# A change to a kernel

A Trainium2 kernel in Tile for eight cores. Each change is traced through the code before it is run; then its result is given, and at the end why.

## The inputs

From the reference program:

~~~python
D_MODEL = 1024
BATCH = 1
SEQ = 1024
DEPTH = 2
DEC_BATCH = 1
DEC_SEQ = 2048
PAST_LEN = 128
N_EVEN = (DEPTH + 1) // 2
N_ODD = DEPTH // 2
EPS = 1e-6
F32 = jnp.float32
S5_WIDTH = D_MODEL // 2
S5_GROUP = 16
S5_GROUPS = S5_WIDTH // S5_GROUP
S5_STATE = 64
DT_MIN = 1e-3
DT_MAX = 1e-1
RW_WIDTH = D_MODEL // 2
RW_HEAD = 64
RW_HEADS = RW_WIDTH // RW_HEAD
RW_LORA_W = 64
RW_LORA_A = 64
RW_LN_EPS = 64e-5
RW_SHIFTED = 3 * RW_WIDTH + RW_LORA_W + RW_LORA_A
EVEN_IN = 2 * S5_WIDTH + RW_SHIFTED + RW_WIDTH
EVEN_MIX = S5_WIDTH + RW_WIDTH
AT_HEADS = 16
AT_KV_HEADS = 4
AT_GROUP = AT_HEADS // AT_KV_HEADS
AT_HEAD_DIM = D_MODEL // AT_HEADS
AT_WINDOW = 128
AT_BLOCK = 128
AT_WIDTH = AT_HEADS * AT_HEAD_DIM
AT_KV_WIDTH = AT_KV_HEADS * AT_HEAD_DIM
ODD_IN = 2 * AT_WIDTH + 2 * AT_KV_WIDTH
NEG_INF = -1e30
kernel_name = "hybrid_s5_rwkv7_swa_encoder"
~~~

The reference program's inputs, by name, type and shape, before any split over the cores:

~~~text
x_prompt: bfloat16 [1, 1024, 1024]
x_sample: bfloat16 [1, 2048, 1024]
ev_norm: bfloat16 [1, 1024]
ev_w_in: bfloat16 [1, 1024, 3200]
s5_a_re: bfloat16 [1, 2, 32, 64]
s5_a_im: bfloat16 [1, 2, 32, 64]
s5_log_dt: bfloat16 [1, 2, 32]
s5_b_re: bfloat16 [1, 2, 32, 64, 16]
s5_b_im: bfloat16 [1, 2, 32, 64, 16]
s5_c_re: bfloat16 [1, 2, 32, 16, 64]
s5_c_im: bfloat16 [1, 2, 32, 16, 64]
s5_d: bfloat16 [1, 512]
s5_glu_w: bfloat16 [1, 512, 512]
s5_glu_b: bfloat16 [1, 512]
rw_mu: bfloat16 [1, 1664]
rw_w0: bfloat16 [1, 2, 512]
rw_w_up: bfloat16 [1, 2, 64, 512]
rw_a0: bfloat16 [1, 512]
rw_a_up: bfloat16 [1, 64, 512]
rw_k_k: bfloat16 [1, 512]
rw_k_a: bfloat16 [1, 512]
rw_r_k: bfloat16 [1, 8, 64]
rw_ln_g: bfloat16 [1, 512]
rw_ln_b: bfloat16 [1, 512]
ev_w_out: bfloat16 [1, 1024, 1024]
od_norm: bfloat16 [1, 1024]
od_w_in: bfloat16 [1, 1024, 2560]
at_q_norm: bfloat16 [1, 64]
at_k_norm: bfloat16 [1, 64]
at_sink: bfloat16 [1, 16]
od_w_out: bfloat16 [1, 1024, 1024]
~~~

## The kernel

This version passes the check below. Parts that the changes do not touch are left out, as marked.

~~~python
import math
import ml_dtypes
import numpy as np
import concourse.bass as bass
import concourse.tile as tile
from concourse import mybir
F16 = mybir.dt.float16
BF = mybir.dt.bfloat16
F32 = mybir.dt.float32
AF = mybir.ActivationFunctionType
OP = mybir.AluOpType
AX = mybir.AxisListType
RG = [list(range(8))]
# ... lines 14 to 37 left out
def _host_consts():
# ... lines 39 to 55 left out
    nm = np.zeros((128, 6, 2, 64), np.float32)
    r = sp
    for l, b in enumerate((1, 2, 4, 8, 16, 32)):
        pair = (r // (2 * b)) == (q // (2 * b))
        lo = pair & ((r // b) % 2 == 1) & ((q // b) % 2 == 0)
# ... lines 61 to 64 left out
    c["eye8"] = np.tile((sp == q).astype(np.float16)[:, None, :], (1, 8, 1))
# ... lines 66 to 70 left out
    pb = np.concatenate([np.arange(32)[::-1], np.arange(64)[::-1]])
# ... lines 72 to 90 left out
    sl = 2.0 ** (-8.0 * np.arange(1, 17) / 16)
    c["isl"] = np.tile((1 / sl)[None], (128, 1)).astype(np.float32)
    return c
SLOPES = [float(np.exp2(np.float32(-8.0 * h / 16))) for h in range(1, 17)]
def kernel(tc, ins, outs):
    nc = tc.nc
    pid = nc.partition_id()
    PE, V, S, G, Y = nc.tensor, nc.vector, nc.scalar, nc.gpsimd, nc.sync
    hc = _host_consts()
# ... lines 100 to 109 stand in the diff
            t = pc.tile(list(a.shape), dt, name="c_" + name)
            idx = tuple(slice(None) for _ in a.shape)
            Y.dma_start(out=t[idx], in_=d[idx])
            return t
        ident = const("ident")
        pa = tc.sbuf_pool(name="pa", bufs=1, side="right")
        esA = ExitStack()
        pa = esA.enter_context(pa)
# ... lines 118 to 239 stand in the diff
        TOEP = p5.tile([128, 4, 4, 512], F16, name="TOEP")
        ROT = p5.tile([128, 4, 4, 96], F32, name="ROT")
        DEC = p5.tile([128, 4, 96], F32, name="DEC")
        sel = const("sel")
        identb = pc.tile([128, 128], BF, name="identb")
        V.tensor_copy(identb[:], ident[:])
        def s5_setup():
            def T(shape, dt=F32, name="s5t"):
                return pa.tile(shape, dt, name=name)
# ... lines 249 to 255 left out
            for d in range(2):
                Y.dma_start(out=ld[d * 64:d * 64 + 64], in_=ins["s5_log_dt"][0, d].partition_broadcast(64))
# ... lines 258 to 260 left out
            for j, n in enumerate(("re", "im")):
                Y.dma_start(out=ar0[:, j], in_=ins["s5_a_" + n][0].rearrange("d g n -> g d n"))
                Y.dma_start(out=cr0[:, j], in_=ins["s5_c_" + n][0].rearrange("d g c n -> (g c) d n"))
                for d in range(2):
# ... lines 265 to 270 stand in the diff
            for j in range(2):
                tp = bank([128, 128], BF)
                PE.transpose(tp[:, 0:4], ar0[:, j].rearrange("g d n -> g (d n)"), identb[0:4, 0:4])
                PE.transpose(tp[:, 64:128], cr0[:, j].rearrange("g d n -> g (d n)"), identb[0:64, 0:64])
                V.tensor_copy(A[:, j], tp[:, 0:4])
                V.tensor_copy(C[:, j].rearrange("p g c -> p (g c)"), tp[:, 64:128])
# ... lines 277 to 353 left out
            def cm(out, pw1, v1, pw2, v2, op, n, eng):
                def pb(t):
                    return t.unsqueeze(2).to_broadcast([128, n, 16])
                def vb(t):
                    return t.unsqueeze(1).to_broadcast([128, n, 16])
                m1 = pa.tile([128, 34, 16], F32, name="m1", tag="m1" + eng, bufs=1)
                m2 = pa.tile([128, 34, 16], F32, name="m2", tag="m2" + eng, bufs=1)
                e = V if eng == "v" else G
                e.tensor_tensor(m1[:, 0:n], pb(pw1), vb(v1), OP.mult)
# ... lines 363 to 369 stand in the diff
                cm(WB[:, 1, g], P2[:, 0, g], BB[:, 1, g], P2[:, 1, g], BB[:, 0, g], OP.add, 32, e)
            for ri in range(2):
                for gh in range(2):
                    tp = bank([128, 2, 4, 128], F16)
                    for g in range(2):
                        for a in range(4):
                            PE.transpose(tp[:, g, a], WB[:, ri, gh * 2 + g, a * 8:a * 8 + 8].rearrange("p s c -> p (s c)"), ident[:])
                    (S.copy if gh else V.tensor_copy)(WST[:, ri, gh * 2:gh * 2 + 2], tp[:])
# ... lines 378 to 380 left out
            for g in range(4):
                kb = []
                for d in range(2):
                    h = slice(d * 64, d * 64 + 64)
                    o = 2 if d else 0
                    b = bank([16, 32, 16])
                    for ri in range(2):
                        PE.matmul(b[:], lhsT=BH[h, ri, g], rhs=CL[h, ri, g, o:o + 32], start=(ri == 0), stop=(ri == 1))
                    kb.append(b)
                V.tensor_tensor(dd[:, g], dd[:, g], kb[0][:, 0], OP.add)
                V.tensor_tensor(KR[:, g, 31], dd[:, g], kb[1][:, 31], OP.add)
                S.copy(KR[:, g, 0:31], kb[1][:, 0:31])
                V.tensor_copy(KR[:, g, 32:63], kb[0][:, 1:32])
            for i in range(8):
# ... lines 395 to 401 stand in the diff
                for k in range(8):
                    PE.matmul(pb[:], lhsT=hT[:, k, i * 128:(i + 1) * 128], rhs=wZ[j][:, k], start=(k == 0), stop=(k == 7))
                th = pw.tile([128, 512], F32, name="zth")
                S.activation(th[:], pb[:], AF.Tanh, scale=0.5)
                V.tensor_scalar(th[:], th[:], 0.5, 0.5, OP.mult, OP.add)
                V.tensor_tensor(zs[:, i, j], pb[:], th[:], OP.mult)
        esA.close()
        pg = es.enter_context(tc.sbuf_pool(name="pg", bufs=1, side="right", reuse_waits="tile"))
        wglu = pg.tile([128, 4, 512], BF, name="wglu")
        Y.dma_start(out=wglu[:], in_=ins["s5_glu_w"][0].rearrange("(c p) n -> p c n", p=128))
        bglu = pg.tile([1, 512], BF, name="bglu")
        Y.dma_start(out=bglu[:], in_=ins["s5_glu_b"][0].unsqueeze(0))
# ... lines 414 to 421 stand in the diff
        EM = pr.tile([128, NCH], F32, name="EM")
        YL = pr.tile([128, 24, 64], F16, name="YL")
        BV = pr.tile([128, 24, 64], F16, name="BV")
        SST = pr.tile([128, NCH, 64], F16, name="SST")
        YB = pr.tile([128, 24, 64], F16, name="YB")
        phalf = pr.tile([128, 8], F32, name="phalf")
# ... lines 428 to 432 left out
        def group(seq, t0):
# ... lines 434 to 436 left out
            xb = [bufs[b][seq] for b in range(3)]
            def win(b, tl, w, n=128):
                o = PADL + (t0 + tl) * 128 + w
                return xb[b][:, o:o + n]
            cp = bank([128, 512])
            for j, w in enumerate((0, -1, 1)):
                PE.matmul(cp[:], lhsT=dg[:, 2, min(j, 1)], rhs=win(2, 0, w, 512), start=(j == 0), stop=(j == 2))
# ... lines 444 to 449 stand in the diff
                pb = bank([128, 4, 2, 64])
                for tl in range(4):
# ... lines 452 to 458 stand in the diff
                for tl in range(2):
                    q = hf * 2 + tl
                    PE.matmul(pb[:, tl], lhsT=twla[:, q * 128:(q + 1) * 128], rhs=wl[:], start=True, stop=False)
                    PE.matmul(pb[:, tl], lhsT=ones[:], rhs=bl[:], start=False, stop=True)
# ... lines 463 to 468 stand in the diff
                PE.matmul(ex[:, :, d], lhsT=cum[:, 2 * d], rhs=sa[:, :, d * 64:(d + 1) * 64], start=True, stop=True)
                PE.matmul(ic[:, :, d], lhsT=cum[:, 2 * d + 1], rhs=sa[:, :, d * 64:(d + 1) * 64], start=True, stop=True)
            md = bank([128, 8])
            for tl in range(4):
                PE.matmul(md[:, 2 * tl:2 * tl + 2], lhsT=sa[:, tl, 0:128], rhs=half[:], start=True, stop=True)
            S.activation(EM[:, c0:c0 + 8], md[:], AF.Exp, scale=-C0)
            EA = pt.tile([128, 4, 2, 64], F32, name="EA", bufs=1)
            ER = pt.tile([128, 4, 2, 64], F32, name="ER", bufs=1)
            EB = pt.tile([128, 4, 2, 64], F32, name="EB", bufs=1)
# ... lines 478 to 483 stand in the diff
            t2 = pt.tile([128, 4, 64], F16, name="t2")
            kr = pt.tile([128, 4, 64], F16, name="kr")
            bb = pt.tile([128, 4, 64], F16, name="bb")
            st = pt.tile([128, 4, 4], F32, name="st")
            V.tensor_tensor(kk[:], k, chv(0), OP.mult)
            G.tensor_tensor(t1[:], kk[:], kk[:], OP.mult)
            V.tensor_reduce(st[:, 0], t1[:], AX.X, OP.add)
            G.tensor_scalar(st[:, 0], st[:, 0], 1e-24, None, OP.max)
            G.tensor_tensor(st[:, 1], st[:, 0], phalf[:, 0:4], OP.pow)
            V.tensor_tensor(kk[:], kk[:], st[:, 1].unsqueeze(2).to_broadcast([128, 4, 64]), OP.mult)
            V.tensor_tensor(t2[:], a, chv(1), OP.mult)
            V.tensor_tensor(t2[:], t2[:], chv(5), OP.add)
            V.tensor_tensor(kr[:], k, t2[:], OP.mult)
            V.tensor_tensor(bb[:], kk[:], a, OP.mult)
            rr = pt.tile([128, 4, 64], F32, name="rr", tag="t1", bufs=1)
            G.tensor_tensor(rr[:], r, chv(4), OP.mult)
# ... lines 500 to 505 stand in the diff
            ka = pt.tile([128, 4, 2, 64], BF, name="ka")
            def bc(q):
                return q.unsqueeze(2).to_broadcast([128, 4, 2, 64])
            for d in range(2):
                V.tensor_tensor(AM[:, :, d, 0], kk[:], EA[:, :, d], OP.mult)
                V.tensor_tensor(be[:, :, d], bb[:], EB[:, :, d], OP.mult)
                V.tensor_tensor(ka[:, :, d], kr[:], EB[:, :, d], OP.mult)
# ... lines 513 to 518 stand in the diff
                for tl in range(2):
                    q = hf * 2 + tl
# ... lines 521 to 526 stand in the diff
                    gb = bank([128, 2, 2, 2, 64])
                    dr = slice(d * 64, d * 64 + 64)
                    for tl in range(2):
                        q = hf * 2 + tl
                        for p in range(2):
                            pp = slice(p * 64, p * 64 + 64)
                            for j in range(2):
                                PE.matmul(gb[pp, tl, j], lhsT=FT[dr, q, j, pp], rhs=FT[dr, q, 2:4, pp], start=True, stop=True)
# ... lines 535 to 540 stand in the diff
            Yt = pt.tile([128, 4, 2, 64], F16, name="Yt", tag="Yt", bufs=3)
            t3 = pt.tile([128, 4, 2, 64], F16, name="t3", tag="Pn")
            for d in range(2):
# ... lines 544 to 549 stand in the diff
                for q, d, p in quad:
# ... lines 551 to 556 stand in the diff
                    for n, (q, d, p) in enumerate(quad):
                        PE.matmul(xp[p, q, d], lhsT=Yt[p, q, d], rhs=Pn[p, q, d], start=False, stop=(n == 15), skip_group_check=True)
                    X2 = pt.tile([128, 4, 2, 64], F16, name="X", tag="X", bufs=3)
                    S.copy(X2[:], xp[:])
                yp = bank([128, 4, 2, 64])
                PE.matmul(yp[:], lhsT=ident[:], rhs=Yt[:], start=True, stop=False, skip_group_check=True)
                for n, (q, d, p) in enumerate(quad):
                    PE.matmul(yp[p, q, d], lhsT=Pn[p, q, d], rhs=Yt[p, q, d], start=False, stop=(n == 15), skip_group_check=True)
# ... lines 565 to 574 stand in the diff
                for q, d, p in quad:
                    if q // 2 == hf:
                        PE.matmul(zp[p, q - 2 * hf, d], lhsT=Yt[p, q, d], rhs=AM[p, q, d], start=True, stop=True)
                if hf:
# ... lines 579 to 584 stand in the diff
                PE.matmul(mq[:, :, 0], lhsT=ident[:], rhs=eye8[:, 0:4], start=True, stop=False, skip_group_check=True)
                PE.matmul(mq[:, :, 1], lhsT=identb[:], rhs=FT[:, :, 3, pp], start=False, stop=False, skip_group_check=True)
                for q in range(4):
                    for d in range(2):
                        dr = slice(d * 64, d * 64 + 64)
# ... lines 590 to 592 left out
                V.tensor_tensor(MQ[:, c0 + p:c0 + 8:2].rearrange("p q a n -> p q (a n)"), mq[:].rearrange("p q a n -> p q (a n)"),
                                emv.unsqueeze(2).to_broadcast([128, 4, 128]), OP.mult)
                ncp = bank([128, 4, 64])
                for q in range(4):
                    for d in range(2):
                        dr = slice(d * 64, d * 64 + 64)
# ... lines 599 to 604 stand in the diff
                    pp = slice(p * 64, p * 64 + 64)
                    for d in range(2):
                        PE.matmul(yl[pp, q], lhsT=GT[pp, d, q, 1, 1], rhs=v[pp, q], start=(d == 0), stop=False)
                        PE.matmul(yl[pp, q], lhsT=GT[pp, d, q, 0, 1], rhs=nWU[pp, q, d, 1], start=False, stop=(d == 1))
            S.copy(YL[:, g0:g0 + 4], yl[:])
        def chain_init(seq):
            lo, n = (0, 16) if seq == 0 else (16, 32)
            G.memset(SST[0:64, lo], 0.0)
            G.memset(SST[64:128, lo + n - 1], 0.0)
        def chain(seq, steps):
            lo, n = (0, 16) if seq == 0 else (16, 32)
# ... lines 616 to 627 stand in the diff
                    c = 2 * (g0 + q) + p
# ... lines 629 to 644 stand in the diff
            V.tensor_tensor(YB[:, g0:g0 + n], y[:], BV[:, g0:g0 + n], OP.add)
        UU = pr.tile([128, 4, 4, 96], F16, name="UU")
        HIN = pr.tile([128, 2, 4, 96], F16, name="HIN")
        YA0 = pr.tile([96, 4, 512], F16, name="YA0")
        YAg = pr.tile([96, 32, 64], F16, name="YAg")
        def s5_main():
            for g in range(4):
                ub = bank([128, 384])
                for sq in range(2):
                    J = (32, 64)[sq]
                    o = ub[:, 0:128] if sq == 0 else ub[:, 128:384]
                    uvw = bufs[1][sq][0:64, PADL:PADL + LEN[sq]].rearrange("p (j a s) -> p a j s", a=4, s=8)
# ... lines 657 to 662 stand in the diff
                for g in range(4):
                    for a in range(4):
                        PE.matmul(b[:, g], lhsT=WST[:, ri, g, 3 - a], rhs=UU[:, g, a], start=(a == 0), stop=(a == 3))
# ... lines 666 to 671 stand in the diff
            G.tensor_tensor(T[1][:], si[:], ROT[:, 1], OP.mult)
            G.tensor_tensor(T[0][:], T[0][:], T[1][:], OP.add)
# ... lines 674 to 679 stand in the diff
            for src, dst in ((T[0], sr), (T[2], si)):
                for h, rev in ((slice(0, 64), 0), (slice(64, 128), 1)):
                    V.tensor_tensor_scan(fl(dst, h, rev), fl(DEC, h, rev), fl(src, h, rev), 0.0, OP.mult, OP.add)
            G.tensor_tensor(T[0][:], sr[:], ROT[:, 2], OP.mult)
# ... lines 684 to 694 stand in the diff
                    PE.matmul(b[:], lhsT=UU[:, g, a], rhs=TOEP[:, g, 3 - a], start=(a == 0), stop=False)
# ... lines 696 to 726 stand in the diff
            inc = 0
            for j in range(2):
                inc += cc.remote_dma_broadcast_einops(ybr[:, 1 + j], YB[:, 8 + j:24:2], remote_sem=cc.sems[1], rearrange="R t S c -> S t R c")
            cc.wait_inc(cc.sems[1], inc, acquire=[ybr[:, 1:3]])
        if DBG:
            DBG.dump("YB", YB[:])
            DBG.dump("YAg", YAg[:])
        esR.close()
        esX.close()
        pd = es.enter_context(tc.sbuf_pool(name="pd", bufs=1, reuse_waits="tile"))
        p2 = es.enter_context(tc.sbuf_pool(name="p2", bufs=2, reuse_waits="tile"))
        wo1 = pd.tile([128, 8, 1024], BF, name="wo1")
        Y.dma_start(out=wo1[:], in_=ins["ev_w_out"][0].rearrange("(c p) n -> p c n", p=128))
# ... lines 740 to 749 left out
        S.dma_start(out=wo2[:], in_=ins["od_w_out"][0].rearrange("(c p) n -> p c n", p=128))
        g2 = pd.tile([128, 1024], BF, name="g2")
        Y.dma_start(out=g2[:], in_=ins["od_norm"][0].partition_broadcast(128))
        qkb = pd.tile([128, 2, 64], BF, name="qkb")
        Y.dma_start(out=qkb[:, 0], in_=ins["at_q_norm"][0].partition_broadcast(128))
        Y.dma_start(out=qkb[:, 1], in_=ins["at_k_norm"][0].partition_broadcast(128))
        skb = pd.tile([128, 16], BF, name="skb")
        Y.dma_start(out=skb[:], in_=ins["at_sink"][0].partition_broadcast(128))
        nd = pd.tile([128, 3, 384], BF, name="nd")
        Y.dma_start(out=nd[:], in_=nc.inline_tensor(hc["nd"], name="hc_nd")[bass.ds(pid, 1)].rearrange("o p i k -> p (o i) k"))
        isl = pd.tile([128, 16], F32, name="isl")
        Y.dma_start(out=isl[:], in_=nc.inline_tensor(hc["isl"], name="hc_isl")[:, :])
        x2 = pd.tile([128, 3, 1024], BF, name="x2")
        Y.dma_start(out=x2[:, 0], in_=ins["x_prompt"][0])
        Y.dma_start(out=x2[:, 1:3], in_=ins["x_sample"][0].rearrange("(j p) d -> p j d", p=128))
# ... lines 765 to 771 left out
        for i in range(3):
            yaf = yar[:, i].rearrange("p r c -> p (r c)")
            tp = bank([128, 4, 128], F16)
# ... lines 775 to 778 left out
            gb = bank([128, 512])
# ... lines 780 to 790 left out
        for i in range(3):
            V.tensor_tensor(mix[:, i, 1], ybr[:, i].rearrange("p r c -> p (r c)"), zs[:, i, 1], OP.mult)
            tp = bank([128, 8, 128], F16)
# ... lines 794 to 799 left out
            for j in range(2):
                ob = bank([128, 512])
# ... lines 802 to 808 left out
        kvall = nc.dram_tensor("kvall", [8, 128, 1536], F16)
# ... lines 810 to 835 left out
        with tc.collective(replica_groups=RG, shared_outs=[kvall[:, :, :]], sems=1) as cc:
            inc = cc.remote_dma_broadcast_einops(kvall[:, :, :].rearrange("r p n -> p r n"), kv[:].rearrange("p i a n -> p (i a n)"), remote_sem=cc.sems[0], repeat="R p f -> S p R f")
            cc.wait_inc(cc.sems[0], inc, acquire=[kvall[:, :, :]])
        for i in range(3):
            for j in range(2):
# ... lines 841 to 845 left out
                tp = bank([128, 4, 128], F16)
# ... lines 847 to 861 left out
        for n, blk in enumerate(blocks):
# ... lines 863 to 865 left out
            tp = bank([128, 4, 128], F16)
            for h in range(4):
                PE.transpose(tp[:, h], kd[:, h].rearrange("p u n -> p (u n)"), ident[:])
            V.tensor_copy(kT[:, :, n], tp[:])
        yo = pd.tile([128, 3, 1024], BF, name="yo")
        yall = [pd.tile([128, 8, 1024], BF, name="yall%d" % i, tag=("wo1", "w2q", "w2z")[i]) for i in range(3)]
        for i in range(3):
            b0 = (0, 3, 4)[i]
# ... lines 874 to 896 stand in the diff
            V.tensor_tensor(den[:], den[:], es_[:], OP.add)
            V.reciprocal(den[:], den[:])
            og = p2.tile([128, 1024], F16, name="og")
            for j in range(2):
                of = p2.tile([128, 8, 64], F32, name="of")
                V.tensor_tensor(of[:], ob[j][:], den[:, j * 8:j * 8 + 8].unsqueeze(2).to_broadcast([128, 8, 64]), OP.mult)
                G.tensor_tensor(og[:, j * 512:(j + 1) * 512], of[:].rearrange("p h n -> p (h n)"), sz[:, i, j * 512:(j + 1) * 512], OP.mult)
            tp = bank([128, 8, 128], F16)
# ... lines 905 to 914 left out
        with tc.collective(replica_groups=RG, shared_outs=[t[:] for t in yall], sems=3) as cc:
            for i in range(3):
                inc = cc.remote_dma_broadcast_einops(yall[i][:], yo[:, i], remote_sem=cc.sems[i], repeat="R p f -> S p R f")
                cc.wait_inc(cc.sems[i], inc, acquire=[yall[i][:]])
                if i == 0:
                    dst = outs[0][0].rearrange("(r p) d -> p r d", p=128)
                else:
                    dst = outs[1][0].rearrange("(r j p) d -> j p r d", p=128, j=2)[i - 1]
                for q in range(2):
                    (S if q else Y).dma_start(out=dst[:, q * 4:q * 4 + 4], in_=yall[i][:, q * 4:q * 4 + 4])
~~~

## The check

Each version is built for the chip and then run in the instruction-level simulator with its race detector on. The run must end, and the outputs must be finite and agree with the reference within bounds. A version can fail by a data race, a semaphore race, a deadlock, NaN or inf, wrong values, a read of memory that it has not written, or a refusal by the build. The simulator fills memory that was never written with NaN and refuses most reads of bytes that still belong to an earlier tile. Tile gives a tile its slot at its first write; tiles of one tag take their slots in the order in which the code first writes them, while other ready work may be reordered; a deadlock over slots is found when the kernel is built.

## Change 1, to the kernel above

~~~diff
--- before.py
+++ after.py
@@ -100,10 +100,19 @@
     from contextlib import ExitStack
     es = ExitStack()
     with es:
-        ps = es.enter_context(tc.psum_pool(name="ps", bufs=8))
+        ps = es.enter_context(tc.psum_pool(name="ps", bufs=6))
+        pcb = es.enter_context(tc.psum_pool(name="pcb", bufs=2))
         pc = es.enter_context(tc.sbuf_pool(name="pc", bufs=1))
         def bank(shape, dt=F32):
             return ps.tile(shape, dt, name="bk")
+        def run(streams):
+            live = [[off, g] for off, g in streams]
+            while live:
+                for e in list(live):
+                    if e[0] > 0:
+                        e[0] -= 1
+                    elif next(e[1], "end") == "end":
+                        live.remove(e)
         def const(name, dt=F16):
             a = hc[name]
             d = nc.inline_tensor(a, name="hc_" + name)
@@ -118,122 +127,11 @@
         x = pa.tile([128, 3, 1024], BF, name="x")
         Y.dma_start(out=x[:, 0], in_=ins["x_prompt"][0])
         Y.dma_start(out=x[:, 1:3], in_=ins["x_sample"][0].rearrange("(j p) d -> p j d", p=128))
+        pw = es.enter_context(tc.sbuf_pool(name="pw", bufs=2))
+        esX = ExitStack()
+        px = esX.enter_context(tc.sbuf_pool(name="px", bufs=1))
         gB = pa.tile([128, 1024], BF, name="gB")
         S.dma_start(out=gB[:], in_=ins["ev_norm"][0].partition_broadcast(128))
-        W = ins["ev_w_in"][0].rearrange("(c p) n -> p c n", p=128)
-        wC = pa.tile([128, 8, 128], BF, name="wC")
-        S.dma_start(out=wC[:], in_=W[:, :, 2560:2688])
-        wA = pa.tile([128, 8, 8, 2, 64], BF, name="wA")
-        wB = pa.tile([128, 8, 8, 2, 64], BF, name="wB")
-        for n, (dst, hf, off) in enumerate(((wA, 0, 1024), (wA, 1, 1536), (wB, 0, 0), (wB, 1, 2048))):
-            raw = pa.tile([128, 8, 512], BF, name="raw", tag="raw", bufs=2)
-            (S if n % 2 else Y).dma_start(out=raw[:], in_=W[:, :, off:off + 512])
-            V.tensor_copy(dst[:, :, :, hf, :], raw[:].rearrange("p c (h n) -> p c h n", h=8))
-        wZ = []
-        for n, off in enumerate((512, 2688)):
-            raw = pa.tile([128, 8, 512], BF, name="raw", tag="raw", bufs=2)
-            (S if n % 2 else Y).dma_start(out=raw[:], in_=W[:, :, off:off + 512])
-            wZ.append(raw)
-        cum = const("cum")
-        half = const("half")
-        gmask = const("gmask")
-        nmask = const("nmask")
-        eye8 = const("eye8")
-        mu = pc.tile([128, 3], BF, name="mu")
-        for col, (off, dyn) in enumerate([(0, 64), (None, 0), (1536, 0)]):
-            pass
-        mrow = ins["rw_mu"][0]
-        V.memset(mu[:], 0.0)
-        Y.dma_start(out=mu[0:64, 0:1], in_=mrow[bass.ds(pid * 64, 64)].unsqueeze(1))
-        Y.dma_start(out=mu[64:128, 0:1], in_=mrow[bass.ds(pid * 64 + 512, 64)].unsqueeze(1))
-        Y.dma_start(out=mu[64:128, 1:2], in_=mrow[bass.ds(pid * 64 + 1024, 64)].unsqueeze(1))
-        Y.dma_start(out=mu[:, 2:3], in_=mrow[1536:1664].unsqueeze(1))
-        muf = pc.tile([128, 2, 3], F32, name="muf")
-        V.tensor_scalar(muf[:, 0], mu[:], -1.0, 1.0, OP.mult, OP.add)
-        V.tensor_scalar(muf[:, 1], mu[:], 0.5, 0.0, OP.mult, OP.add)
-        dg = pc.tile([128, 3, 2, 128], F16, name="dg")
-        for b in range(3):
-            for j in range(2):
-                V.tensor_scalar(dg[:, b, j], ident[:], muf[:, j, b:b + 1], None, OP.mult)
-        wl = pc.tile([128, 192], F16, name="wl")
-        V.memset(wl[:], 0.0)
-        wlb = pc.tile([128, 192], BF, name="wlb")
-        V.memset(wlb[:], 0.0)
-        for d in range(2):
-            Y.dma_start(out=wlb[0:64, d * 64:(d + 1) * 64], in_=ins["rw_w_up"][0, d])
-        Y.dma_start(out=wlb[64:128, 128:192], in_=ins["rw_a_up"][0])
-        V.tensor_copy(wl[:], wlb[:])
-        bl = pc.tile([1, 192], BF, name="bl")
-        for d in range(2):
-            Y.dma_start(out=bl[0:1, d * 64:(d + 1) * 64], in_=ins["rw_w0"][0, d].unsqueeze(0))
-        Y.dma_start(out=bl[0:1, 128:192], in_=ins["rw_a0"][0].unsqueeze(0))
-        ones = pc.tile([1, 128], F16, name="ones")
-        V.memset(ones[:], 1.0)
-        chb = pc.tile([128, 5, 64], BF, name="chb")
-        for j, n in enumerate(["rw_k_k", "rw_k_a", "rw_ln_g", "rw_ln_b"]):
-            Y.dma_start(out=chb[:, j], in_=ins[n][0].partition_broadcast(128))
-        Y.dma_start(out=chb[:, 4], in_=ins["rw_r_k"][0, 0].partition_broadcast(128))
-        chp = pc.tile([128, 6, 64], F16, name="chp")
-        V.tensor_copy(chp[:, 0:5], chb[:])
-        V.tensor_scalar(chp[:, 5], chb[:, 1], -1.0, 1.0, OP.mult, OP.add)
-        def chv(j, n=4):
-            return chp[:, j:j + 1, :].to_broadcast([128, n, 64])
-        zs = pc.tile([128, 3, 2, 512], F16, name="zs")
-        ss = pa.tile([128, 3], F32, name="ss")
-        rs = pa.tile([128, 3], F32, name="rs")
-        epsr = pc.tile([128, 3], F32, name="epsr")
-        G.memset(epsr[:], -0.5)
-        sqj = pa.tile([128, 1024], F16, name="sqj")
-        hT = pa.tile([128, 8, 384], F16, name="hT")
-        srcA = pa.tile([128, 8, 384], F16, name="srcA")
-        srcB = pa.tile([128, 8, 384], F16, name="srcB")
-        srcC = pa.tile([128, 384], F16, name="srcC")
-        pw = es.enter_context(tc.sbuf_pool(name="pw", bufs=2))
-        def rms(xin, gb, hTt, pool, sqj, ss, rs, tiles=(0, 1, 2)):
-            for i in tiles:
-                S.activation(sqj[:], xin[:, i], AF.Square, accum_out=ss[:, i:i + 1])
-                G.tensor_scalar(ss[:, i:i + 1], ss[:, i:i + 1], 1.0 / 1024, 1e-6, OP.mult, OP.add)
-                G.tensor_tensor(rs[:, i:i + 1], ss[:, i:i + 1], epsr[:, i:i + 1], OP.pow)
-                xn = pool.tile([128, 1024], F16, name="xn")
-                V.scalar_tensor_tensor(xn[:], xin[:, i], rs[:, i:i + 1], gb[:], OP.mult, OP.mult)
-                tp = bank([128, 8, 128], F16)
-                for k in range(8):
-                    PE.transpose(tp[:, k], xn[:, k * 128:(k + 1) * 128], ident[:])
-                S.copy(hTt[:, 0:4, i * 128:(i + 1) * 128], tp[:, 0:4])
-                V.tensor_copy(hTt[:, 4:8, i * 128:(i + 1) * 128], tp[:, 4:8])
-        rms(x, gB, hT, pw, sqj, ss, rs)
-        def proj(dst, lhs, eng):
-            pb = bank([128, 384])
-            for k in range(8):
-                PE.matmul(pb[:], lhsT=lhs(k), rhs=hT[:, k], start=(k == 0), stop=(k == 7))
-            (S.copy if eng else V.tensor_copy)(dst, pb[:])
-        proj(srcC[:], lambda k: wC[:, k], 0)
-        def two(w, k, h):
-            return w[:, k, h].rearrange("p a n -> p (a n)")
-        for h in range(8):
-            proj(srcA[:, h], lambda k: two(wA, k, h), h % 2)
-        for h in range(8):
-            proj(srcB[:, h], lambda k: two(wB, k, h), h % 2)
-        esX = ExitStack()
-        px = esX.enter_context(tc.sbuf_pool(name="px", bufs=1))
-        LEN = [1024, 2048]
-        PADL = 16
-        bufs = [[px.tile([128, PADL + n + PADL], F16, name="xb%s%d" % (b, i)) for i, n in enumerate(LEN)] for b in "ABC"]
-        for b in range(3):
-            for i, n in enumerate(LEN):
-                G.memset(bufs[b][i][:, 0:PADL], 0.0)
-                G.memset(bufs[b][i][:, PADL + n:], 0.0)
-        def inner(b, i):
-            return bufs[b][i][:, PADL:PADL + LEN[i]]
-        sl = [slice(0, 128), slice(128, 384)]
-        with tc.collective(replica_groups=RG, shared_outs=[inner(b, i) for b in range(3) for i in range(2)], sems=2) as cc:
-            for i in range(2):
-                n = [128, 256][i]
-                inc = 0
-                inc += cc.remote_dma_broadcast_einops(inner(2, i).rearrange("p (r f) -> p r f", r=8), srcC[:, sl[i]], remote_sem=cc.sems[i], repeat="R p f -> S p R f")
-                for b, sr in ((0, srcA), (1, srcB)):
-                    inc += cc.remote_dma_broadcast_einops(inner(b, i).rearrange("p (r f) -> p r f", r=8), sr[:, :, sl[i]], remote_sem=cc.sems[i], rearrange="R p S f -> S p R f")
-                cc.wait_inc(cc.sems[i], inc, acquire=[inner(b, i) for b in range(3)])
         p5 = esX.enter_context(tc.sbuf_pool(name="p5", bufs=1))
         CL = p5.tile([128, 2, 4, 34, 16], F16, name="CL")
         WST = p5.tile([128, 2, 4, 4, 128], F16, name="WST")
@@ -265,6 +163,7 @@
                     Y.dma_start(out=br0[d * 64:d * 64 + 64, j], in_=ins["s5_b_" + n][0, d].rearrange("g n c -> n g c"))
             db = T([16, 4, 16], BF, name="db")
             Y.dma_start(out=db[:], in_=ins["s5_d"][0].rearrange("(g c) -> g c", c=16).partition_broadcast(16))
+            yield
             A = T([128, 2, 4], name="A5")
             C = T([128, 2, 4, 16], name="C5")
             B = T([128, 2, 4, 16], name="B5")
@@ -363,7 +262,7 @@
                 e.tensor_tensor(m2[:, 0:n], pb(pw2), vb(v2), OP.mult)
                 e.tensor_tensor(out, m1[:, 0:n], m2[:, 0:n], op)
             for g in range(4):
-                e = "vvgv"[g]
+                e = "vgvg"[g]
                 cm(CL[:, 0, g], PR[:, 0, g], C[:, 0, g], PR[:, 1, g], C[:, 1, g], OP.subtract, 34, e)
                 cm(CL[:, 1, g], PR[:, 2, g], C[:, 0, g], PR[:, 0, g], C[:, 1, g], OP.subtract, 34, e)
                 cm(WB[:, 0, g], P2[:, 0, g], BB[:, 0, g], P2[:, 1, g], BB[:, 1, g], OP.subtract, 32, e)
@@ -395,7 +294,121 @@
                 for a in range(4):
                     o = 8 * a + i
                     (Y if a % 2 else S).dma_start(out=TOEP[i * 16:i * 16 + 16, :, a], in_=KR[:, :, o:o + 32].rearrange("p g t c -> p g (t c)"))
-        s5_setup()
+        s5s = s5_setup()
+        next(s5s)
+        W = ins["ev_w_in"][0].rearrange("(c p) n -> p c n", p=128)
+        wC = pa.tile([128, 8, 128], BF, name="wC")
+        S.dma_start(out=wC[:], in_=W[:, :, 2560:2688])
+        wA = pa.tile([128, 8, 8, 2, 64], BF, name="wA")
+        wB = pa.tile([128, 8, 8, 2, 64], BF, name="wB")
+        for n, (dst, hf, off) in enumerate(((wA, 0, 1024), (wA, 1, 1536), (wB, 0, 0), (wB, 1, 2048))):
+            raw = pa.tile([128, 8, 512], BF, name="raw", tag="raw", bufs=2)
+            (S if n % 2 else Y).dma_start(out=raw[:], in_=W[:, :, off:off + 512])
+            V.tensor_copy(dst[:, :, :, hf, :], raw[:].rearrange("p c (h n) -> p c h n", h=8))
+        wZ = []
+        for n, off in enumerate((512, 2688)):
+            raw = pa.tile([128, 8, 512], BF, name="raw", tag="raw", bufs=2)
+            (S if n % 2 else Y).dma_start(out=raw[:], in_=W[:, :, off:off + 512])
+            wZ.append(raw)
+        cum = const("cum")
+        half = const("half")
+        gmask = const("gmask")
+        nmask = const("nmask")
+        eye8 = const("eye8")
+        mu = pc.tile([128, 3], BF, name="mu")
+        for col, (off, dyn) in enumerate([(0, 64), (None, 0), (1536, 0)]):
+            pass
+        mrow = ins["rw_mu"][0]
+        V.memset(mu[:], 0.0)
+        Y.dma_start(out=mu[0:64, 0:1], in_=mrow[bass.ds(pid * 64, 64)].unsqueeze(1))
+        Y.dma_start(out=mu[64:128, 0:1], in_=mrow[bass.ds(pid * 64 + 512, 64)].unsqueeze(1))
+        Y.dma_start(out=mu[64:128, 1:2], in_=mrow[bass.ds(pid * 64 + 1024, 64)].unsqueeze(1))
+        Y.dma_start(out=mu[:, 2:3], in_=mrow[1536:1664].unsqueeze(1))
+        muf = pc.tile([128, 2, 3], F32, name="muf")
+        V.tensor_scalar(muf[:, 0], mu[:], -1.0, 1.0, OP.mult, OP.add)
+        V.tensor_scalar(muf[:, 1], mu[:], 0.5, 0.0, OP.mult, OP.add)
+        dg = pc.tile([128, 3, 2, 128], F16, name="dg")
+        for b in range(3):
+            for j in range(2):
+                V.tensor_scalar(dg[:, b, j], ident[:], muf[:, j, b:b + 1], None, OP.mult)
+        wl = pc.tile([128, 192], F16, name="wl")
+        V.memset(wl[:], 0.0)
+        wlb = pc.tile([128, 192], BF, name="wlb")
+        V.memset(wlb[:], 0.0)
+        for d in range(2):
+            Y.dma_start(out=wlb[0:64, d * 64:(d + 1) * 64], in_=ins["rw_w_up"][0, d])
+        Y.dma_start(out=wlb[64:128, 128:192], in_=ins["rw_a_up"][0])
+        V.tensor_copy(wl[:], wlb[:])
+        bl = pc.tile([1, 192], BF, name="bl")
+        for d in range(2):
+            Y.dma_start(out=bl[0:1, d * 64:(d + 1) * 64], in_=ins["rw_w0"][0, d].unsqueeze(0))
+        Y.dma_start(out=bl[0:1, 128:192], in_=ins["rw_a0"][0].unsqueeze(0))
+        ones = pc.tile([1, 128], F16, name="ones")
+        V.memset(ones[:], 1.0)
+        chb = pc.tile([128, 5, 64], BF, name="chb")
+        for j, n in enumerate(["rw_k_k", "rw_k_a", "rw_ln_g", "rw_ln_b"]):
+            Y.dma_start(out=chb[:, j], in_=ins[n][0].partition_broadcast(128))
+        Y.dma_start(out=chb[:, 4], in_=ins["rw_r_k"][0, 0].partition_broadcast(128))
+        chp = pc.tile([128, 6, 64], F16, name="chp")
+        V.tensor_copy(chp[:, 0:5], chb[:])
+        V.tensor_scalar(chp[:, 5], chb[:, 1], -1.0, 1.0, OP.mult, OP.add)
+        def chv(j, n=4):
+            return chp[:, j:j + 1, :].to_broadcast([128, n, 64])
+        zs = pc.tile([128, 3, 2, 512], F16, name="zs")
+        ss = pa.tile([128, 3], F32, name="ss")
+        rs = pa.tile([128, 3], F32, name="rs")
+        epsr = pc.tile([128, 3], F32, name="epsr")
+        G.memset(epsr[:], -0.5)
+        sqj = pa.tile([128, 1024], F16, name="sqj")
+        hT = pa.tile([128, 8, 384], F16, name="hT")
+        srcA = pa.tile([128, 8, 384], F16, name="srcA")
+        srcB = pa.tile([128, 8, 384], F16, name="srcB")
+        srcC = pa.tile([128, 384], F16, name="srcC")
+        def rms(xin, gb, hTt, pool, sqj, ss, rs, tiles=(0, 1, 2)):
+            for i in tiles:
+                S.activation(sqj[:], xin[:, i], AF.Square, accum_out=ss[:, i:i + 1])
+                G.tensor_scalar(ss[:, i:i + 1], ss[:, i:i + 1], 1.0 / 1024, 1e-6, OP.mult, OP.add)
+                G.tensor_tensor(rs[:, i:i + 1], ss[:, i:i + 1], epsr[:, i:i + 1], OP.pow)
+                xn = pool.tile([128, 1024], F16, name="xn")
+                V.scalar_tensor_tensor(xn[:], xin[:, i], rs[:, i:i + 1], gb[:], OP.mult, OP.mult)
+                tp = bank([128, 8, 128], F16)
+                for k in range(8):
+                    PE.transpose(tp[:, k], xn[:, k * 128:(k + 1) * 128], ident[:])
+                S.copy(hTt[:, 0:4, i * 128:(i + 1) * 128], tp[:, 0:4])
+                V.tensor_copy(hTt[:, 4:8, i * 128:(i + 1) * 128], tp[:, 4:8])
+        rms(x, gB, hT, pw, sqj, ss, rs)
+        def proj(dst, lhs, eng):
+            pb = bank([128, 384])
+            for k in range(8):
+                PE.matmul(pb[:], lhsT=lhs(k), rhs=hT[:, k], start=(k == 0), stop=(k == 7))
+            (S.copy if eng else V.tensor_copy)(dst, pb[:])
+        proj(srcC[:], lambda k: wC[:, k], 0)
+        def two(w, k, h):
+            return w[:, k, h].rearrange("p a n -> p (a n)")
+        for h in range(8):
+            proj(srcA[:, h], lambda k: two(wA, k, h), h % 2)
+        for h in range(8):
+            proj(srcB[:, h], lambda k: two(wB, k, h), h % 2)
+        for _ in s5s:
+            pass
+        LEN = [1024, 2048]
+        PADL = 16
+        bufs = [[px.tile([128, PADL + n + PADL], F16, name="xb%s%d" % (b, i)) for i, n in enumerate(LEN)] for b in "ABC"]
+        for b in range(3):
+            for i, n in enumerate(LEN):
+                G.memset(bufs[b][i][:, 0:PADL], 0.0)
+                G.memset(bufs[b][i][:, PADL + n:], 0.0)
+        def inner(b, i):
+            return bufs[b][i][:, PADL:PADL + LEN[i]]
+        sl = [slice(0, 128), slice(128, 384)]
+        with tc.collective(replica_groups=RG, shared_outs=[inner(b, i) for b in range(3) for i in range(2)], sems=2) as cc:
+            for i in range(2):
+                n = [128, 256][i]
+                inc = 0
+                inc += cc.remote_dma_broadcast_einops(inner(2, i).rearrange("p (r f) -> p r f", r=8), srcC[:, sl[i]], remote_sem=cc.sems[i], repeat="R p f -> S p R f")
+                for b, sr in ((0, srcA), (1, srcB)):
+                    inc += cc.remote_dma_broadcast_einops(inner(b, i).rearrange("p (r f) -> p r f", r=8), sr[:, :, sl[i]], remote_sem=cc.sems[i], rearrange="R p S f -> S p R f")
+                cc.wait_inc(cc.sems[i], inc, acquire=[inner(b, i) for b in range(3)])
         for i in range(3):
             for j in range(2):
                 pb = bank([128, 512])
@@ -414,8 +427,8 @@
         yar = pg.tile([128, 3, 8, 64], F16, name="yar")
         ybr = pg.tile([128, 3, 8, 64], F16, name="ybr")
         esR = ExitStack()
-        pr = esR.enter_context(tc.sbuf_pool(name="pr", bufs=1))
-        pt = esR.enter_context(tc.sbuf_pool(name="pt", bufs=2))
+        pr = esR.enter_context(tc.sbuf_pool(name="pr", bufs=1, reuse_waits="tile"))
+        pt = esR.enter_context(tc.sbuf_pool(name="pt", bufs=2, reuse_waits="tile"))
         NCH = 48
         MQ = pr.tile([128, NCH, 2, 64], BF, name="MQ")
         NCt = pr.tile([128, NCH, 64], F16, name="NCt")
@@ -444,6 +457,7 @@
             twla = pt.tile([128, 512], F16, name="twla", bufs=1)
             S.activation(twla[0:64], cp[0:64], AF.Tanh)
             S.copy(twla[64:128], cp[64:128])
+            yield
             rk = pt.tile([128, 4, 2, 64], F16, name="rk")
             uv = pt.tile([128, 4, 2, 64], F16, name="uv")
             for b, dst in ((0, rk), (1, uv)):
@@ -452,7 +466,8 @@
                     for j, w in enumerate((0, -1, 1)):
                         PE.matmul(pb[:, tl], lhsT=win(b, tl, w), rhs=dg[:, b, min(j, 1)], start=(j == 0), stop=(j == 2))
                 (V.tensor_copy if b else S.copy)(dst[:], pb[:])
-                r, k, v = rk[:, :, 0], rk[:, :, 1], uv[:, :, 1]
+                yield
+            r, k, v = rk[:, :, 0], rk[:, :, 1], uv[:, :, 1]
             sa = pt.tile([128, 4, 192], F16, name="sa")
             for hf in range(2):
                 pb = bank([128, 2, 192])
@@ -463,6 +478,7 @@
                 th = pt.tile([128, 2, 192], F32, name="lth", bufs=1)
                 S.activation(th[:], pb[:], AF.Tanh, scale=0.5)
                 V.tensor_scalar(sa[:, hf * 2:hf * 2 + 2], th[:], 0.5, 0.5, OP.mult, OP.add)
+            yield
             ex = bank([128, 4, 2, 64])
             ic = bank([128, 4, 2, 64])
             for d in range(2):
@@ -478,6 +494,7 @@
             S.activation(EA[:], ex[:], AF.Exp, scale=-C0)
             S.activation(ER[:], ic[:], AF.Exp, scale=-C0)
             S.activation(EB[:], ic[:], AF.Exp, scale=C0)
+            yield
             a = sa[:, :, 128:192]
             kk = pt.tile([128, 4, 64], F16, name="kk")
             t1 = pt.tile([128, 4, 64], F32, name="t1", bufs=1)
@@ -500,6 +517,7 @@
             G.tensor_tensor(rr[:], rr[:], kr[:], OP.mult)
             V.tensor_reduce(st[:, 2], rr[:], AX.X, OP.add)
             V.tensor_tensor(BV[:, g0:g0 + 4], v, st[:, 2].unsqueeze(2).to_broadcast([128, 4, 64]), OP.mult)
+            yield
             AM = pt.tile([128, 4, 2, 2, 64], BF, name="AM")
             ro = pt.tile([128, 4, 2, 64], BF, name="ro")
             be = pt.tile([128, 4, 2, 64], BF, name="be")
@@ -513,6 +531,7 @@
                 G.tensor_tensor(ro[:, :, d], r, ER[:, :, d], OP.mult)
             al = pt.tile([128, 4, 2, 64], BF, name="al")
             G.tensor_copy(al[:], AM[:, :, :, 0])
+            yield
             FT = pt.tile([128, 4, 4, 128], BF, name="FT")
             for hf in range(2):
                 tp = bank([128, 2, 4, 128], BF)
@@ -521,6 +540,7 @@
                     for j, sr in enumerate((be, ka, al, ro)):
                         PE.transpose(tp[:, tl, j], sr[:, q].rearrange("p d n -> p (d n)"), identb[:])
                 (V.tensor_copy if hf else S.copy)(FT[:, hf * 2:hf * 2 + 2], tp[:])
+            yield
             GT = pt.tile([128, 2, 4, 2, 2, 64], BF, name="GT")
             for hf in range(2):
                 for d in range(2):
@@ -535,6 +555,7 @@
                     V.tensor_tensor(GT[:, d, hf * 2:hf * 2 + 2].rearrange("p a b c n -> p (a b) (c n)"),
                                     gb[:].rearrange("p a b c n -> p (a b) (c n)"),
                                     gmask[:, d].rearrange("p c n -> p (c n)").unsqueeze(1).to_broadcast([128, 4, 128]), OP.mult)
+            yield
             def nmb(l):
                 return nmask[:, l].unsqueeze(1).to_broadcast([128, 4, 2, 64])
             X = pt.tile([128, 4, 2, 64], F16, name="X", tag="X", bufs=3)
@@ -544,6 +565,7 @@
                 G.tensor_tensor(t3[:, :, d], GT[:, d, :, 0, 0], nmask[:, 0, d:d + 1].to_broadcast([128, 4, 64]), OP.mult)
             G.tensor_tensor(Yt[:].rearrange("p a b n -> p (a b) n"), t3[:].rearrange("p a b n -> p (a b) n"), eye8[:], OP.add)
             V.transpose(X[:].rearrange("p a b n -> p (a b n)"), Yt[:].rearrange("p a b n -> p (a b n)"))
+            yield
             quad = [(q, d, slice(p * 64, p * 64 + 64)) for q in range(4) for d in range(2) for p in range(2)]
             for l in range(1, 6):
                 pp = bank([128, 4, 2, 64])
@@ -551,6 +573,7 @@
                     PE.matmul(pp[p, q, d], lhsT=GT[p, d, q, 0, 0], rhs=X[p, q, d], start=True, stop=True)
                 Pn = pt.tile([128, 4, 2, 64], F16, name="Pn")
                 V.tensor_tensor(Pn[:], pp[:], nmb(l), OP.mult)
+                yield
                 if l < 5:
                     xp = bank([128, 4, 2, 64])
                     PE.matmul(xp[:], lhsT=ident[:], rhs=X[:], start=True, stop=False, skip_group_check=True)
@@ -565,10 +588,12 @@
                 Y2 = pt.tile([128, 4, 2, 64], F16, name="Yt", tag="Yt", bufs=3)
                 S.copy(Y2[:], yp[:])
                 X, Yt = X2, Y2
+                yield
             mv = bank([128, 4, 2, 64])
             for q, d, p in quad:
                 PE.matmul(mv[p, q, d], lhsT=GT[p, d, q, 1, 0], rhs=v[p, q], start=True, stop=True)
             V.tensor_copy(AM[:, :, :, 1], mv[:])
+            yield
             nWU = pt.tile([128, 4, 2, 2, 64], BF, name="nWU")
             for hf in range(2):
                 zp = bank([128, 2, 2, 2, 64])
@@ -579,6 +604,7 @@
                     V.tensor_scalar(nWU[:, 2:4], zp[:], -1.0, None, OP.mult)
                 else:
                     S.mul(nWU[:, 0:2], zp[:], -1.0)
+            yield
             for p in range(2):
                 pp = slice(p * 64, p * 64 + 64)
                 mq = bank([128, 4, 2, 64])
@@ -599,6 +625,7 @@
                         PE.matmul(ncp[dr, q], lhsT=ka[pp, q, d], rhs=v[pp, q], start=True, stop=False)
                         PE.matmul(ncp[dr, q], lhsT=be[pp, q, d], rhs=nWU[pp, q, d, 1], start=False, stop=True)
                 V.tensor_tensor(NCt[:, c0 + p:c0 + 8:2], ncp[:], emv.unsqueeze(2).to_broadcast([128, 4, 64]), OP.mult)
+                yield
             yl = bank([128, 4, 64])
             for q in range(4):
                 for p in range(2):
@@ -616,12 +643,15 @@
             for i in steps:
                 if i >= n - 1:
                     continue
-                cb = bank([128, 2, 64])
+                cb = pcb.tile([128, 2, 64], F32, name="cb")
                 for d, (c, nx) in enumerate(((lo + i, lo + i + 1), (lo + n - 1 - i, lo + n - 2 - i))):
                     dr = slice(d * 64, d * 64 + 64)
                     PE.matmul(cb[dr, d], lhsT=MQ[dr, c, 0], rhs=SST[dr, c], start=True, stop=True)
                     V.scalar_tensor_tensor(SST[dr, nx], cb[dr, d], EM[dr, c:c + 1], NCt[dr, c], OP.mult, OP.add)
+                if i % 2:
+                    yield
         def final(g0, n=8):
+            yield
             yp = bank([128, n, 64])
             for q in range(n):
                 for p in range(2):
@@ -629,16 +659,19 @@
                     PE.matmul(yp[p * 64:p * 64 + 64, q], lhsT=MQ[:, c, 1], rhs=SST[:, c], start=True, stop=True)
             y = pt.tile([128, n, 64], F32, name="yf", bufs=1)
             sq = pt.tile([128, n, 64], F32, name="ysq", bufs=1)
+            yield
             s1 = pt.tile([128, n], F32, name="s1")
             s2 = pt.tile([128, n], F32, name="s2")
             V.tensor_tensor(y[:], yp[:], YL[:, g0:g0 + n], OP.add)
             V.tensor_reduce(s1[:], y[:], AX.X, OP.add)
             V.tensor_scalar(s1[:], s1[:], 1.0 / 64, None, OP.mult)
             V.tensor_tensor(y[:], y[:], s1[:].unsqueeze(2).to_broadcast([128, n, 64]), OP.subtract)
+            yield
             S.activation(sq[:], y[:], AF.Square)
             V.tensor_reduce(s2[:], sq[:], AX.X, OP.add)
             G.tensor_scalar(s2[:], s2[:], 1.0 / 64, 64e-5, OP.mult, OP.add)
             G.tensor_tensor(s2[:], s2[:], phalf[:, 0:n], OP.pow)
+            yield
             V.tensor_tensor(y[:], y[:], s2[:].unsqueeze(2).to_broadcast([128, n, 64]), OP.mult)
             G.tensor_tensor(y[:], y[:], chv(2, n), OP.mult)
             G.tensor_tensor(y[:], y[:], chv(3, n), OP.add)
@@ -657,6 +690,7 @@
                     for i in range(8):
                         PE.matmul(o.rearrange("p (a j) -> p a j", a=4), lhsT=sel[:, g, 112 - 16 * i:240 - 16 * i], rhs=uvw[:, :, :, 7 - i], start=(i == 0), stop=(i == 7))
                     S.copy(UU[:, g, :, sq * 32:sq * 32 + J], o.rearrange("p (a j) -> p a j", a=4))
+                yield
             st = []
             for ri in range(2):
                 b = bank([128, 4, 96])
@@ -666,6 +700,7 @@
                 t = pt.tile([128, 4, 96], F32, name="s5s%d" % ri, bufs=1)
                 S.copy(t[:], b[:])
                 st.append(t)
+                yield
             sr, si = st
             T = [pw.tile([128, 4, 96], F32, name="s5w%d" % i, tag=("zth", "xn")[i % 2]) for i in range(4)]
             G.tensor_tensor(T[0][:], sr[:], ROT[:, 0], OP.mult)
@@ -674,6 +709,7 @@
             G.tensor_tensor(T[2][:], si[:], ROT[:, 0], OP.mult)
             G.tensor_tensor(T[3][:], sr[:], ROT[:, 1], OP.mult)
             G.tensor_tensor(T[2][:], T[2][:], T[3][:], OP.subtract)
+            yield
             def fl(t, h, rev):
                 f = t[h].rearrange("p g j -> p (g j)")
                 return f[:, ::-1] if rev else f
@@ -684,11 +720,13 @@
             G.tensor_tensor(T[1][:], si[:], ROT[:, 3], OP.mult)
             G.tensor_tensor(T[2][:], si[:], ROT[:, 2], OP.mult)
             G.tensor_tensor(T[3][:], sr[:], ROT[:, 3], OP.mult)
+            yield
             G.memset(HIN[0:64, :, :, 0], 0.0)
             G.memset(HIN[64:128, :, :, 95], 0.0)
             for h, o, i in ((slice(0, 64), slice(1, 96), slice(0, 95)), (slice(64, 128), slice(0, 95), slice(1, 96))):
                 V.tensor_tensor(HIN[h, 0, :, o], T[0][h, :, i], T[1][h, :, i], OP.subtract)
                 V.tensor_tensor(HIN[h, 1, :, o], T[2][h, :, i], T[3][h, :, i], OP.add)
+            yield
             for g in range(4):
                 b = bank([96, 512])
                 for a in range(4):
@@ -696,31 +734,28 @@
                 for ri in range(2):
                     PE.matmul(b[:], lhsT=HIN[:, ri, g], rhs=CL[:, ri, g, 1:33], start=False, stop=(ri == 1))
                 (S.copy if g % 2 else V.tensor_copy)(YA0[:, g], b[:])
+                yield
             S.activation(YAg[:].rearrange("p t (g c) -> p g t c", g=4), YA0[:].rearrange("p g (t c) -> p g t c", c=16), AF.Gelu_apprx_tanh)
-        s5_main()
-        def a2a_in(t, lo, n):
-            return t
-        YAd = nc.dram_tensor("ya_scr", [3072, 64], F16)
-        Y.dma_start(out=YAd[:, :].rearrange("(j t) c -> j (t c)", t=32), in_=YAg[:].rearrange("p t c -> p (t c)"))
-        with tc.collective(replica_groups=RG, shared_outs=[yar[:]], sems=1) as cc:
-            inc = cc.remote_dma_broadcast_einops(yar[:, 0], YAd[0:1024].rearrange("(s t) c -> t s c", t=128), remote_sem=cc.sems[0], rearrange="R t S c -> S t R c")
-            for j in range(2):
-                inc += cc.remote_dma_broadcast_einops(yar[:, 1 + j], YAd[1024:3072].rearrange("(s j t) c -> j t s c", j=2, t=128)[j], remote_sem=cc.sems[0], rearrange="R t S c -> S t R c")
-            cc.wait_inc(cc.sems[0], inc, acquire=[yar[:]])
-        group(0, 0)
-        group(0, 4)
+        def s5_send():
+            yield from s5_main()
+            YAd = nc.dram_tensor("ya_scr", [3072, 64], F16)
+            Y.dma_start(out=YAd[:, :].rearrange("(j t) c -> j (t c)", t=32), in_=YAg[:].rearrange("p t c -> p (t c)"))
+            with tc.collective(replica_groups=RG, shared_outs=[yar[:]], sems=1) as cc:
+                inc = cc.remote_dma_broadcast_einops(yar[:, 0], YAd[0:1024].rearrange("(s t) c -> t s c", t=128), remote_sem=cc.sems[0], rearrange="R t S c -> S t R c")
+                for j in range(2):
+                    inc += cc.remote_dma_broadcast_einops(yar[:, 1 + j], YAd[1024:3072].rearrange("(s j t) c -> j t s c", j=2, t=128)[j], remote_sem=cc.sems[0], rearrange="R t S c -> S t R c")
+                cc.wait_inc(cc.sems[0], inc, acquire=[yar[:]])
         chain_init(0)
-        chain(0, range(16))
-        group(1, 0)
-        group(1, 12)
         chain_init(1)
-        chain(1, range(0, 8))
-        final(0)
-        group(1, 4)
-        group(1, 8)
-        chain(1, range(8, 32))
-        final(8)
-        final(16)
+        def lane(gs):
+            for g in gs:
+                yield from group(*g)
+        def post(seq, first, n):
+            yield from chain(seq, range(first, n))
+            for q in range(n // 16):
+                yield from final((0 if seq == 0 else 8) + 8 * q)
+        run([(0, lane([(1, 0), (1, 4), (0, 0)])), (8, lane([(1, 12), (1, 8), (0, 4)])), (12, s5_send()), (50, post(1, 0, 32))])
+        run([(0, post(0, 0, 16))])
         with tc.collective(replica_groups=RG, shared_outs=[ybr[:]], sems=2) as cc:
             inc = cc.remote_dma_broadcast_einops(ybr[:, 0], YB[:, 0:8], remote_sem=cc.sems[0], rearrange="R t S c -> S t R c")
             cc.wait_inc(cc.sems[0], inc, acquire=[ybr[:, 0]])
@@ -874,23 +909,28 @@
             mx = p2.tile([128, 16], F32, name="mx")
             nm = p2.tile([128, 16], F32, name="nm")
             den = p2.tile([128, 16], F32, name="den")
-            ob = [bank([128, 8, 64]) for _ in range(2)]
-            for h in range(16):
+            ob = [pcb.tile([128, 8, 64], F32, name="cb") for _ in range(2)]
+            def head(h, i=i, b0=b0, mx=mx, nm=nm, den=den, ob=ob):
                 hp = slice((h % 2) * 64, (h % 2) * 64 + 64)
                 sb = bank([128, 384])
                 PE.matmul(sb[:], lhsT=qT[hp, i, h // 2], rhs=kT[hp, h // 4, b0:b0 + 3], start=True, stop=True)
                 sc = p2.tile([128, 384], F32, name="sc", bufs=3)
                 V.tensor_tensor_reduce(sc[:], sb[:], nd[:, i], SLOPES[h], sink[:, h:h + 1], OP.add, OP.max, accum_out=mx[:, h:h + 1])
                 G.tensor_scalar(nm[:, h:h + 1], mx[:, h:h + 1], -1.0, None, OP.mult)
+                yield
                 pr_ = p2.tile([128, 384], F16, name="prb", bufs=3)
                 S.activation(pr_[:], sc[:], AF.Exp, bias=nm[:, h:h + 1], accum_out=den[:, h:h + 1])
+                yield
                 tp = bank([128, 3, 128], F16)
                 for k in range(3):
                     PE.transpose(tp[:, k], pr_[:, k * 128:(k + 1) * 128], ident[:])
                 pT = p2.tile([128, 3, 128], F16, name="pT", bufs=3)
                 (S.copy if h % 4 == 3 else V.tensor_copy)(pT[:], tp[:])
+                yield
                 for k in range(3):
                     PE.matmul(ob[h // 8][:, h % 8], lhsT=pT[:, k], rhs=blocks[b0 + k][:, 1, (h // 4) * 64:(h // 4) * 64 + 64], start=(k == 0), stop=(k == 2))
+                yield
+            run([(h, head(h)) for h in range(16)])
             es_ = p2.tile([128, 16], F32, name="es_")
             V.tensor_tensor(es_[:], sink[:], mx[:], OP.subtract)
             S.activation(es_[:], es_[:], AF.Exp)
~~~

### Trace

1. The hunks in order.
 - PSUM pool `ps` goes from 8 to 6 slots and a new `pcb` has 2. `run` is a round-robin driver.
 - `pw`, `esX`, `px` and `p5` are opened earlier. Weight loads, constants, `rms`, the projections and the first exchange move below `s5_setup`.
 - `s5_setup` becomes a generator, with one `yield` after its loads. Engine letters become `"vgvg"`.
 - `pr` and `pt` get `reuse_waits="tile"`.
 - `group`, `chain`, `final` and `s5_main` become generators. `chain` takes `cb` from `pcb`.
 - `s5_send` wraps `s5_main` and its exchange. Two lanes, `s5_send` and `post(1, 0, 32)` run interleaved with offsets 0, 8, 12 and 50. `post(0, 0, 16)` follows.
 - The attention heads become generators. `ob` moves to `pcb`.

2. PSUM space. The Trainium skill gives 8 banks of 2 KiB per partition. 6 + 2 = 8, and `ob` of [128, 8, 64] F32 is 8·64·4 = 2048 bytes, one bank. `cb` is 512 bytes in the same tag. It fits.

3. The early move. Does `s5_setup` use something not yet made? Before its `yield` the printed lines only load tiles by DMA. After it come `identb`, `ident` and `bank`, all defined above. `for _ in s5s: pass` drains it before `TOEP`, `CL` or `WST` is read in `s5_main`. `epsr`, `hT` and `chv` are defined before `rms` and `group`. `"vgvg"` uses tags `m1v` and `m1g`, with SBUF operands in `G.tensor_tensor`, legal there. Lines 277 to 353 are left out, so nothing more is claimed about them.

4. The clock of `run`. An entry with offset n decrements in rounds 0 to n−1 and first advances in round n. Within a round the order is lane 0, lane 1, `s5_send`, `post`. Yields in one `group`:
 - after `twla`: 1; after each of two `b` trips: 2, 3; after `sa`: 4; after `EB`: 5; after `BV`: 6; after `al`: 7; after `FT`: 8; after `GT`: 9; after `V.transpose`: 10;
 - two in each of the five `l` trips: 11 to 20;
 - after `mv`: 21; after `nWU`: 22; after each `p` trip: 23, 24.
 Then `yl` runs, and the next `group` starts in the same `next`. So a group's segment s runs at offset + s − 1, and the next group is 24 rounds later.

5. Slots in `pt` with two lanes. Lane 0 group 1 runs segments at rounds 0 to 24, lane 1 at 8 to 32.
 - One-slot tags `EA`, `ER`, `EB` live in segments 5 to 7: rounds 4–6, then 12–14. No overlap.
 - `uv` (read last by `yl`): 2–24, 10–32, then lane 0 again at 26. Two slots suffice.
 - `GT`: 8–24, 16–32, and the third at 32, when the first is finished.
 - `Yt`, three slots: first writes at 15, 17, 17 (lane 1), 19, 19 (lane 1), 21, 23. The one at 21 needs lane 1's first, last read at 19. The one at 23 needs lane 0's last, read by `zp` at 21.
 - `X`: 15, 17, 17, 19, 21; the one at 21 needs the second, last read at 18.
 - `Pn`: at 18 lane 0 needs its own tile last read at 17; lane 1 needs `t3`, read at 17.
 No cycle is found.

6. Banks across yields. Most `bank` tiles are consumed before the next `yield`. `final`'s `yp` stays live across one `yield`. Could a later bank that needs its slot block its reader? The reader `V.tensor_tensor(y[:], yp[:], YL[...])` depends on the `yp` matmuls and `YL`, not on the later bank, and other ready work may go ahead of a tile waiting for a slot. It closes.

7. The chain against the groups that feed it. `post(1, 0, 32)` calls `chain` with lo = 16, n = 32. `if i % 2: yield` makes round 50 + k run i = 2k and 2k + 1.
 Each step reads `MQ[dr, c, 0]`, `NCt[dr, c]` and `EM[dr, c:c + 1]` for c = 16 + i (d = 0) and c = 47 − i (d = 1).
 The definition of `c0` is in the left-out lines 434 to 436. The printed `c = 2 * (g0 + q) + p` in `final`, eight chunks per group, `final(8)` for the first half of sequence 1 and `lo` = 16 fix it as 16 + 2·t0 for sequence 1.
 The writers are `MQ[:, c0 + p:c0 + 8:2]` and `NCt[:, c0 + p:c0 + 8:2]`: p = 0 in segment 23, p = 1 in segment 24.
 - (1, 0): chunks 16–23, rounds 22 and 23.
 - (1, 4): chunks 24–31, rounds 46 and 47.
 - (1, 12): chunks 40–47, rounds 8 + 22 = 30 and 31.
 - (1, 8): c0 = 32, chunks 32–39, rounds 8 + 24 + 22 = 54 and 55.

8. First trips: round 50, i = 0, 1, chunks 16, 17 and 47, 46, all written. Round 53, i = 6, 7, chunks 22, 23 and 41, 40, written.
 Round 54, i = 8: d = 0 reads chunk 24, written by round 47. d = 1 reads chunk 47 − 8 = 39. That is c0 + 7, an odd chunk, in the slice `33, 35, 37, 39` of p = 1. Lane 1 has in round 54 just done p = 0 (32, 34, 36, 38) and stopped at `yield` 23. Chunk 39 is traced only in round 55.
 Thus `PE.matmul(cb[dr, d], lhsT=MQ[dr, c, 0], rhs=SST[dr, c], ...)` stands in the code before the write of those bytes, and so does the read of `NCt[64:128, 39]`.

9. Is there an earlier writer of chunk 39? `MQ` and `NCt` are fresh tiles of `pr`. No printed memset writes `MQ` or `NCt`; `chain_init`'s memsets cover `SST` only. The other groups write other chunks. `EM` for 32–39 comes from segment 5, round 36, and is fine. Tile makes dependencies from the order of the trace: the later write becomes a write after the read, so the read is pinned before it. No schedule repairs it.

10. The rest of the chain. Round 54, i = 9 reads chunk 38, p = 0, just written. Round 55, i = 10 reads chunk 37 after lane 1's p = 1 in the same round. Chunk 39 is the one late chunk. It feeds every later state of the reverse direction from chunk 38 down to 16.

11. Remaining places. `post(0, ...)` starts after both lanes have ended. `final(8)` reads `YL` of groups traced by round 48, at round 67. In the heads, head h runs stage s at round h + s − 1, and earlier heads go first in a round. `sc`, `prb` and `pT` each live two rounds with three slots, and defaults bind `mx`, `den` and `ob`. `s5_send` has no `yield` inside its collective. These hold.

12. Ranking. The certain fault is the matmul at i = 8, d = 1, reading `MQ[64:128, 39, 0]` one round before its first write. It is met before any result is compared. The bytes are either never written or left by an earlier tile in reused space. NaN in the outputs would only follow from that read. The forecast is a refused read of unwritten memory.

Verdict before the run: it reads memory that it has not written, or goes out of bounds (chance of passing: 4 in 100).

### Result

The version read memory that it had not written, or went out of bounds.

~~~text
concourse.bass_interp.WorkerFailure: Worker process crashed during simulation: 1 (exit code 1), 2 (exit code 1), 3 (exit code 1), 4 (exit code 1), 5 (exit code 1), 6 (exit code 1), 7 (exit code 1), 8 (exit code 1)
Worker 1 raised RuntimeError: Attempt to read data for sbuf tensor MQ_870 (id: 129) accessed memory that's potentially conflicting with
- x_115 (line 127, id: 7)
(The other workers' errors are in this exception's `raised`, and on stderr.)
~~~

## Trying a fix

Step 8 found it. Worker 1's `MQ_870` (id 129) fits `MQ[64:128, 39, 0]`, read in round 54 but written in 55; `x_115` (line 127, id 7) is the earlier `pa` tile there. Offset 50 is the fault; one round more puts lane 1's write first.

~~~diff
--- before.py
+++ after.py
@@ -755,5 +755,5 @@
             for q in range(n // 16):
                 yield from final((0 if seq == 0 else 8) + 8 * q)
-        run([(0, lane([(1, 0), (1, 4), (0, 0)])), (8, lane([(1, 12), (1, 8), (0, 4)])), (12, s5_send()), (50, post(1, 0, 32))])
+        run([(0, lane([(1, 0), (1, 4), (0, 0)])), (8, lane([(1, 12), (1, 8), (0, 4)])), (12, s5_send()), (51, post(1, 0, 32))])
         run([(0, post(0, 0, 16))])
         with tc.collective(replica_groups=RG, shared_outs=[ybr[:]], sems=2) as cc:
~~~

With offset 51, i = 8 and 9 run in round 55, after lane 1 has written chunks 33, 35, 37 and 39 there. Chunk 24 was written in round 47, so every chain read follows its write, for `NCt` too. `final` moves one round, its `yp` still spanning one yield with fewer than six later banks between. The main risk is a fault in the second exchange or the attention heads that the stop hid. Chance of passing: 86 in 100.

The patched version passed the check.

The run confirms that one more round puts every write ahead of its reads and uncovers no second fault; it names no chunk, so 39 rests on step 7's reading of the left-out `c0`. Chunk 24 was written in round 46, not 47 as said above: it is an even chunk, written in the p = 0 trip of `group(1, 4)`. It was not run on a chip. The patch cures the fault; `post(1, 0, 32)` starts one round later and still ends before lane 1 does. The order still hangs on a count of yields. Starting lane 1 at 7 should serve likewise, untried.

## Why change 1 failed

Tile takes dependencies from the order in which the code makes the accesses, so a read traced before its only write is never made to wait for it. Before the change `group(1, 8)` stood ahead of `chain(1, range(8, 32))`, so straight-line order protected these reads; fixed offsets replaced it. A chip would be harmed: the matmul would take stale bytes and spoil the reverse state from chunk 38 downward (not run).

The trace in hindsight. The forecast was right, and step 8 decided it. Recounting the 24 yields and the four groups' rounds bears out steps 4, 7 and 8. Step 7 infers `c0` from the indexing in `final`, as its lines are left out; step 3 leaves lines 277 to 353 open. The result settles the doubt in step 12: the bytes belonged to an earlier tile, `x`. The pass of the patched version, which moves one offset by one round, agrees with the count.

To carry over. When straight-line Tile code becomes interleaved generators with fixed start offsets, count the yields of each producer and consumer and compare rounds for every index, the reverse direction included: a read that is traced before its write is ordered before it, wherever the two lines stand in the source.
